# A change to a kernel

A Trainium2 kernel in raw Bass. Each change is traced through the code before it is run; then its result is given, and at the end why.

## The inputs

From the reference program:

~~~python
D_MODEL = 1024
BATCH = 1
SEQ = 512
DEPTH = 2
GRID_W = 64
CTX_LEN = 256
HEAD_DIM = 64
N_Q_HEADS = 8
N_KV_HEADS = 2
GQA_GROUP = N_Q_HEADS // N_KV_HEADS
ATTN_WIDTH = N_Q_HEADS * HEAD_DIM
KV_WIDTH = N_KV_HEADS * HEAD_DIM
CONV_GROUPS = 4
CONV_WIDTH = CONV_GROUPS * 64
CONV_K = 3
FOURIER_GROUPS = 4
FOURIER_GROUP_DIM = 64
FOURIER_WIDTH = FOURIER_GROUPS * FOURIER_GROUP_DIM
N_BRANCHES = 3
D_FF = 4 * D_MODEL
Q_BLOCK = 128
ROPE_THETA = 10000.0
ROPE_HALF = HEAD_DIM // 2
EPS = 1e-6
N_MOD = 6
OFF_B = 0
OFF_C = OFF_B + CONV_WIDTH
OFF_X = OFF_C + CONV_WIDTH
OFF_F = OFF_X + CONV_WIDTH
OFF_Q = OFF_F + FOURIER_WIDTH
OFF_K = OFF_Q + ATTN_WIDTH
OFF_V = OFF_K + KV_WIDTH
OFF_G = OFF_V + KV_WIDTH
IN_WIDTH = OFF_G + N_BRANCHES * D_MODEL
N_EVEN = (DEPTH + 1) // 2
N_ODD = DEPTH // 2
CONF_WIDTH = D_MODEL // 2
CONF_KERNEL = 31
LRU_WIDTH = D_MODEL // 2
LRU_HEADS = 8
LRU_HEAD_DIM = LRU_WIDTH // LRU_HEADS
LRU_CONV = 4
LRU_C = 8.0
AB_OUT = CONF_WIDTH + LRU_WIDTH
def setup_inputs(seed=0):
    out = dict(first_inputs(seed))
    for name, value in second_inputs(seed + 1).items():
        if name != "x":
            out[name + "_2"] = value
    return out
def setup_inputs(seed=0):
    import zlib
    import numpy as np
    out = dict(_drawn_inputs(seed))
    spreads = {}
    factors = {'ctx': 2.874,
     'g_q': 8.0,
     'g_k': 8.0,
     'conf_ln_b_2': 3.896,
     'lru_b_a_2': 22.341,
     'lru_b_x_2': 8.0}
    for name, (base, spread) in spreads.items():
        noise = np.random.default_rng([zlib.crc32(name.encode()), seed]).standard_normal(out[name].shape)
        drawn = base * np.exp(spread * noise) if base else spread * noise
        out[name] = __import__('jax').numpy.asarray(drawn.astype(out[name].dtype))
    for name, factor in factors.items():
        out[name] = (out[name] * factor).astype(out[name].dtype)
    return out
~~~

## The kernel

This version passes the check below. Parts that the changes do not touch are left out, as marked.

~~~python
from contextlib import ExitStack
import numpy as np
import concourse.bass as bass
from concourse import mybir
F32 = mybir.dt.float32
F32R = mybir.dt.float32r
ALU = mybir.AluOpType
ACT = mybir.ActivationFunctionType
AX_X = mybir.AxisListType.X
P = 128
D = 1024
KB = D // P
SEQ = 512
CTX = 256
DEPTH = 2
HEAD = 64
N_HEADS = 8
N_MOD = 6
FF = 4096
FF2 = 2816
EPS = 1e-6
R = 4
TILE = KB * P
LEAD = 3
FFN_GROUPS = ((0, 8), (8, 8), (16, 6))
FFN_TILES = sum(2 * n + KB for _, n in FFN_GROUPS)
KT_ALL = (SEQ + CTX) // P
Z_B, Z_C, Z_X, Z_F, Z_Q, Z_K = 0, 2, 4, 6, 8, 12
FIRST = 2 * KB
FIRST_IN_RING = {10: 0, 11: 1, 12: 2, 13: 3}
HALF_GROUPS = {(0, "ctx"): (0, 8, 16), (0, "main"): (1, 0, 0), (1, "main"): (1, 0, 0)}
MOD_STEPS = tuple((i, k, s) for i in range(N_MOD) for k in range(KB) for s in range(2 if i < 2 else 1))
MOD_AT = tuple(u for u in range(60) for _ in range(2 if u % 16 == 4 else 1))
MOD_BUFFERS = 3
assert len(MOD_STEPS) == len(MOD_AT)
def mod_last(i, k):
    return max(n for n, (a, b, _) in enumerate(MOD_STEPS) if (a, b) == (i, k))
SHIFT = 96
FRONT = (Z_F, Z_F + 1, Z_K, Z_Q, "dft", Z_Q + 1, "mix", Z_Q + 2, Z_Q + 3,
         Z_C, Z_X, Z_B, Z_C + 1, Z_X + 1, Z_B + 1, Z_K + 1)
HEAD_BLOCKS = (Z_K, Z_Q, Z_Q + 1, Z_Q + 2, Z_Q + 3)
M_ORDER = (6, 7, 0, 1, 2, 3, 4, 5)
CONF_WIDTH = 31
QK_ORDER = (0, 4, 1, 5, 2, 6, 3, 7)
WARM, WARM_MIXED, WARM_POST = (4, 2, 8), (0, 2, 11), (2, 2, 11)
PE_TAPS = tuple(range(1, 17))
# ... lines 47 to 52 stand in the diff
    return 2 if stream == "main" else 1
def fill_tiles(layer, stream):
    of, g0, n = HALF_GROUPS[layer, stream]
    out = []
    for i in range(16):
        out.append(("gate", i))
        for g in range(g0 + n * i // 16, g0 + n * (i + 1) // 16):
            out += [("mod", 2 * g), ("mod", 2 * g + 1)]
        if i % 4 == 3:
            out.append(("branch", i // 4))
    return out
def vector_columns():
    cols, at = {}, 0
    for name, n in (
        ("c", 8), ("c_ctx", 8), ("b_mod0", 48), ("b_mod1", 48),
        ("g1_0", 8), ("g1_1", 8), ("g2_0", 8), ("g2_1", 8),
        ("w_conv0", 6), ("w_conv1", 6), ("gq0", 1), ("gq1", 1), ("gk0", 1), ("gk1", 1),
        ("pre_mix0", 8), ("pre_mix1", 8), ("post_mix0", 8), ("post_mix1", 8),
        ("pre_ffn0", 8), ("pre_ffn1", 8), ("post_ffn0", 8), ("post_ffn1", 8),
        ("ab_b", 16), ("conf_w", 31 * 4), ("conf_b", 4), ("ln_g", 4), ("ln_b", 4),
        ("lru_w", 16), ("lru_b", 4), ("lru_ba", 4), ("lru_bx", 4), ("lru_lam", 4),
        ("ml_b", 16), ("ml_bg", 1), ("head_g", 8),
    ):
        cols[name] = (at, n)
        at += n
    return cols, at
VCOL, N_VCOL = vector_columns()
def plan():
    steps, at = [], 0
    def add(kind, n, layer=0, stream="main"):
        nonlocal at
        steps.append((kind, layer, stream, at))
        at += n
    def block(layer, stream):
        if (layer, stream) == (0, "main"):
            add("norm1", 0, layer, stream)
            add("roots", 0, 1, "ctx")
        add("front", 15 + mix_tiles(stream), layer, stream)
        add("attn", len(fill_tiles(layer, stream)), layer, stream)
        add("merge", 12, layer, stream)
        add("w_o", 8, layer, stream)
        if (layer, stream) == (0, "ctx"):
# ... lines 95 to 97 left out
    add("mod", FIRST)
    add("norm1", 0, 0, "ctx")
    block(0, "ctx")
    block(0, "main")
    add("kv_norm1", 2, 1, "main")
    block(1, "main")
# ... lines 104 to 117 left out
    return steps, at
def stream_tiles(w):
# ... lines 120 to 123 left out
    def dft():
# ... lines 125 to 127 left out
        for i, fn in enumerate((np.cos, np.sin)):
# ... lines 129 to 144 left out
    def fill(layer, stream):
        w_in, of = w["w_in"][layer], HALF_GROUPS[layer, stream][0]
        for kind, i in fill_tiles(layer, stream):
            if kind == "gate":
                cols(w_in, 14 * P + i % 2 * D + M_ORDER[i // 2] * P, 1)
            elif kind == "mod":
                part = w["w_mod"][of][i % 2 * 512:(i % 2 + 1) * 512, i // 2 * 256:(i // 2 + 1) * 256]
# ... lines 152 to 156 left out
    def lru_gates():
        t = np.zeros((P, 2, 4, P), np.float32)
        for i, name in enumerate(("lru_w_a_2", "lru_w_x_2")):
# ... lines 160 to 173 left out
    for kind, layer, stream, at in plan()[0]:
        assert at == len(out), (kind, at, len(out))
        if kind == "mod":
# ... lines 177 to 179 left out
        elif kind == "front":
            for block in FRONT:
                if block == "dft":
                    dft()
                elif block == "mix":
                    mix(SEQ if stream == "main" else CTX)
                else:
                    cols(w["w_in"][layer], block * P, 1)
        elif kind == "kv_norm1":
            cols(w["w_in"][layer], 12 * P, 2)
        elif kind == "attn":
# ... lines 191 to 287 left out
class Counts:
    def __init__(self):
        self.n, self.i, self.per, self.at = {}, None, {}, {}
    def now(self, sem, more=0):
        n = self.n.get(id(sem), 0) + more
        if self.i is not None and id(sem) in self.per:
# ... lines 294 to 296 left out
    def next(self, sem, n=1):
# ... lines 298 to 302 left out
    def leave(self, turns):
        for k, n in self.n.items():
            one = n - self.at.get(k, 0)
            assert one == self.per.get(k, 0), ("increments of one turn", one, self.per.get(k, 0))
            self.n[k] = self.at.get(k, 0) + turns * one
        self.i, self.per = None, {}
def build(nc, ws, vecs, mats, ropes, x_in, ctx_in, bv_in, out, upto=None):
    steps, n_tiles = plan()
    if upto is not None:
        n_tiles = steps[upto][3]
        steps = steps[:upto]
    with ExitStack() as stack:
        def sb(name, shape, dt=F32):
            return stack.enter_context(nc.sbuf_tensor(name, shape, dt))
        def sem(name):
            return stack.enter_context(nc.semaphore(name))
        raw = sb("raw", [P, R, TILE])
        w_hi = sb("w_hi", [P, R, TILE], F32R)
        w_lo = sb("w_lo", [P, R, TILE], F32R)
# ... lines 322 to 332 left out
        mod = sb("mod", [P, DEPTH, N_MOD * KB, 2])
# ... lines 334 to 385 left out
        w_hi_ready = sem("w_hi_ready")
        w_ready = sem("w_ready")
# ... lines 388 to 450 left out
        s_ln_rstd = sem("ln_rstd_ready")
        s_ln_spread = sem("ln_rstd_spread")
        s_ln = sem("ln_scaled")
        s_conf_hi = sem("conformer_upper")
        s_conf_lo = sem("conformer_lower")
        s_mix_sq = sem("mixed_squares_ready")
        s_mix_sum = sem("mixed_squares_added")
        s_h_sq = sem("residual_squares_ready")
        s_h_sum = sem("residual_squares_added")
        s_h_spread = sem("deferred_rstd_spread")
        s_h_rstd = sem("deferred_rstd_ready")
        s_scaled = sem("first_tiles_scaled")
        s_v_first = sem("first_values_ready")
        s_act = sem("activated")
        s_lam = sem("decay_ready")
        s_row = sem("gate_rows_ready")
        s_col = sem("gate_columns_ready")
        s_row_at = [sem(f"row_at_all_partitions{i}") for i in range(2)]
        s_gated = sem("numerator_gated")
        s_diag = sem("diagonal_ready")
        s_thr = sem("threshold_ready")
        s_normed = sem("head_normed")
        s_qk_hi = sem("qk_upper_ready")
        s_prod = sem("weights_ready")
        s_prod_hi = sem("weights_upper_ready")
        s_den = sem("denominator_ready")
        s_den_sq = sem("denominator_squared")
        s_total = sem("head_total_ready")
        s_acc = sem("squares_summed")
        s_rstd = sem("rstd_ready")
        s_rspread = sem("rstd_spread")
        s_first_in = [sem(f"first_mod_weights_loaded{t}") for t in range(FIRST)]
        s_first = sem("first_mod_weights_multiplied")
        s_first_rows = sem("first_mod_rows_copied")
        s_first_cols = sem("first_mod_columns_ready")
        s_xc_sq = sem("ctx_squares_ready")
        s_first_shift = sem("first_shift_ready")
        s_x_sq = sem("x_squares_ready")
        s_x_added = sem("x_squares_added")
        s_x_sum = sem("x_squares_summed")
        s_x_root = sem("x_roots_ready")
        s_mod_cols = sem("mod_columns_ready")
# ... lines 493 to 498 stand in the diff
            return SEQ if stream == "main" else CTX
        def x_of(stream):
            return x if stream == "main" else xc
        def first_row(i, half):
            return ring[:, 2 * i + half, :]
        def first_rows(i):
            return z[:, 8 + 2 * i:10 + 2 * i, :]
        def two_blocks(buf, b):
            return buf[:, b:b + 2, :].rearrange("p a b -> p (a b)")
        def first_tile(t):
            if t < R:
                return raw[:, t, :]
            if t < 2 * R:
                return two_blocks(x, 2 * (t - R))
            if t in FIRST_IN_RING:
                return raw[:, FIRST_IN_RING[t], :]
            return two_blocks(z, {8: 0, 9: 2, 14: 4, 15: 6}[t])
        def first_columns(i):
            return bank[2 + i][:, 0:2 * KB].rearrange("p (j s) -> p j s", s=2)
        bias_rows, bias_columns = scr[0:8, 1, 0:P], bank[2][:, 2 * KB:2 * KB + 8]
        xc_squares = z[:, 12:16, :].rearrange("p a b -> p (a b)")
        x_total = z[:, 0:2, CTX:]
        def x_square(k):
            return x_total if k == 0 else z[:, 2 + 2 * (k % 2):4 + 2 * (k % 2), CTX:]
        def summed(kind, layer, stream):
            return kind in ("roots", "norm2", "post_mix", "post_ffn") or (kind, layer) == ("pre_mix", 0)
        def first_roots(stream):
            return small[:, 56:60] if stream == "main" else small[:, 60:64]
        first_main = first_roots("main")
        CTX_BLOCKS = {**{56 + k: (k,) for k in range(6)}, 62: (6, 7)}
        CTX_LOWS = {**{57 + k: (k,) for k in range(5)}, 62: (5, 6), 63: (7,)}
        def ctx_normed(k):
            return z[:, k // 2 % 2, k % 2 * CTX:(k % 2 + 1) * CTX]
        def ctx_shift(k):
            return mod[:, 1, k:k + 1, 1:2].rearrange("p a b -> p (a b)")
        CTX_K, ctx_k_square = Z_B, z[:, Z_B + 1, :CTX]
        def summed_at(kind, layer, stream):
            return 0 if (kind, layer, stream) == ("roots", 0, "ctx") else 2
        root_cols, rstd_cols = small[:, 48:52], small[:, 52:56]
        def halves(ap):
            return ap.rearrange("p (g m) -> p g m", g=2)
        def by_parity(ap):
# ... lines 541 to 546 left out
        class Fill:
            def __init__(self, layer, stream, first, shares):
                self.first, self.T, self.layer, self.of = first, length(stream), layer, HALF_GROUPS[layer, stream][0]
                self.tiles = fill_tiles(layer, stream)
# ... lines 551 to 556 left out
                for t, (kind, i) in enumerate(self.tiles):
                    if kind != "mod" or i % 2 == 0:
                        self.job.append(len(self.reader))
                        for _ in range(4 if kind == "branch" else 1):
# ... lines 561 to 567 left out
                    if kind == "mod" and i % 2:
# ... lines 569 to 571 left out
                cost = {"gate": 8 * 3 * self.T, "branch": 8 * 3 * self.T, "mod": 8 * 256}
                total = sum(cost[kind] for kind, _ in self.tiles)
                self.ends, at = [0], 0
                for t, (kind, _) in enumerate(self.tiles):
                    for k in range(8):
                        at += cost[kind] / 8
                        while len(self.ends) < shares and at >= total * len(self.ends) / shares:
# ... lines 579 to 587 left out
        def shares(stream):
            return (5, 7) if stream == "main" else (3, 3)
        def fill_of(layer, stream, first):
            pro, per = shares(stream)
            return Fill(layer, stream, first, pro + per * N_HEADS)
        def branch_read(fl, pair_):
            t = fl.tiles.index(("branch", pair_))
            return fl.reader[fl.job[t] + 3][1]
        def rows_read(fl, half):
            t = fl.tiles.index(("mod", 2 * half))
            return fl.reader[fl.job[t]][1]
        def gate_read(fl, i):
            t = fl.tiles.index(("gate", i))
            return fl.reader[fl.job[t]][1]
        def fill_bank(h, i):
            job = 1 + 3 * h + (0 if h == 7 else i)
            return bank[2][:, :] if job % 2 else ring[:, 3, :]
        def turned_bank(h):
            return bank[2][:, :] if 3 * h % 2 else ring[:, 3, :]
        def head_root(n, w):
            return small[:, 8 * (n % 3):8 * (n % 3) + w]
        def head_rstd(n, w):
            return small[:, 24 + 8 * (n % 3):24 + 8 * (n % 3) + w]
        h_rstd = z[:, 10, :]
        def deferred(kind, layer):
            return 1 if kind == "ml_in" else 2 * layer
        scaled_before = (0, 2, 6)
        def projected(u):
            return scr[:, 0, :] if u == 0 else z[:, QK_ORDER[u - 1], :] if u < 9 else z[:, 15, :]
        def renormed(k):
            return z[:, (8, 9, 11)[k % 3], :]
        def first_raw(u):
            return z[:, 12 + u, :]
        def square_at(k, first, last=None):
            return scr[:, 2 if k == first else 3 if k == last else k % 2, :]
        def mod_weights(tile):
            b = 10 + 2 * (tile % MOD_BUFFERS)
            return z[:, b:b + 2, :].rearrange("p a b -> p (a b)")
        def mod_products(i, s):
            b = 2 + 2 * (2 * (i % 2) + s)
            return z[:, b:b + 2, :].rearrange("p a b -> p (a b)")
        def mod_sums(i):
# ... lines 630 to 635 stand in the diff
            turns = n // size
            turn[0] = None
            if first + turns * size + LEAD > n_tiles:
                turns -= 1
            if turns > 1:
                with eng.Fori(0, turns, 1) as i:
                    C.enter(i, per or {})
                    turn[0] = i
                    for u in range(size):
                        body(first + u, u, i * size)
                    C.leave(turns)
                turn[0] = None
            else:
                turns = 0
            for u in range(turns * size, n):
                body(first + u, u, 0)
        def at(ap, block, off):
            if isinstance(off, int):
                return ap[:, block, :]
            return ap[:, bass.ds(off + block, 1), :].rearrange("p o n -> p (o n)")
        @block.sync
        def _(sp):
            sp.dma_start(vec[:, :], vecs).then_inc(s_vec, 16)
            for t in range(FIRST):
                if t in FIRST_IN_RING:
                    sp.wait_ge(s_first, FIRST_IN_RING[t] + 1)
                sp.dma_start(first_tile(t), ws[t]).then_inc(s_first_in[t], 16)
                if t == R - 1:
                    sp.dma_start(mat[:, :], mats).then_inc(s_mat, 16)
                if t == 2 * R - 1:
                    sp.dma_start(xc[:, :, :], ctx_in.rearrange("(k p) t -> p k t", p=P)).then_inc(s_ctx, 16)
                    sp.dma_start(bias_rows, bv_in.rearrange("o (h p) -> (o h) p", p=P)).then_inc(s_bv, 16)
            for u, t in enumerate(FIRST_IN_RING):
                sp.wait_ge(s_first, t + 1)
                sp.dma_start(raw[:, u, :], ws[FIRST + u]).then_inc(loaded[u], 16)
            sp.dma_start(x[:, :, :], x_in.rearrange("(k p) t -> p k t", p=P)).then_inc(s_in, 16)
            def load(t, at_index, after):
                sp.wait_ge(w_ready, after)
                sp.dma_start(raw[:, t % R, :], at_index).then_inc(loaded[t % R], 16)
            def loads(a, b):
                with sp.Fori(0, (b - a) // R, 1) as i:
                    for u in range(R):
                        sp.wait_ge(w_ready, i * R + (a + u - R + 1))
                        sp.dma_start(raw[:, u, :], ws[bass.ds(i * R + (a + u), 1)].rearrange("o p n -> (o p) n"))\
                            .then_inc(loaded[u], 16)
            def mod_load(tile):
                if tile >= MOD_BUFFERS:
                    sp.wait_ge(s_mod_read, mod_last(*divmod(tile - MOD_BUFFERS, KB)) + 1)
                sp.dma_start(mod_weights(tile), ws[n_tiles + tile]).then_inc(s_mod_in[tile % MOD_BUFFERS], 16)
            mid = -(-ff_main // R) * R
            end = mid + 64
            loads(FIRST + R, mid)
            for t in range(mid, end):
                load(t, ws[t], t - R + 1)
                for tile in range(N_MOD * KB):
                    before = MOD_AT[mod_last(*divmod(tile - MOD_BUFFERS, KB))] if tile >= MOD_BUFFERS else -LEAD - R
                    if t == max(mid, ff_main + before + LEAD + R):
                        mod_load(tile)
            last = n_tiles // R * R
            loads(end, last)
            for t in range(last, n_tiles):
                load(t, ws[t], t - R + 1)
            for k in range(KB):
# ... lines 699 to 704 stand in the diff
            def split(c, off=0):
                t = c + LEAD
                if isinstance(off, int) and t >= n_tiles:
                    return
                act.wait_ge(loaded[t % R], off * (16 // R) + 16 * ((t - FIRST) // R + 1))
                act.wait_ge(tile_done, off + (t + 1))
                nc.scalar.activation(w_hi[:, t % R, :], raw[:, t % R, :], ACT.Copy).then_inc(w_hi_ready, 1)
            def done(c, off=0):
                act.wait_ge(tile_done, off + (c + 1 + R))
            def begun(at_tile):
                act.wait_ge(post, at_tile + R)
            def squares(src, n, T, residual=False):
                for k in range(n):
                    if residual:
                        act.wait_ge(s_x, C.next(s_x))
                    if k >= 2:
                        act.wait_ge(ss_ready, C.next(ss_ready))
                    nc.scalar.activation(scr[:, k % 2, :T], src(k), ACT.Square).then_inc(sq_ready, 1)
                act.wait_ge(ss_ready, C.next(ss_ready, min(n, 2)))
            def root(ps, T, count):
                nc.scalar.activation(scr[:, 2, :T], ps[:, :T], ACT.Sqrt, bias=eps[:, 0:1], scale=1.0 / count)\
                    .then_inc(root_ready, 1)
            def upper(n, src, dst, bias=None, then=None):
                for k in range(n):
                    if k == 4 and then:
                        then()
                    act.wait_ge(t_ready, C.next(t_ready))
                    if bias is None:
                        nc.scalar.activation(dst(k), src(k), ACT.Copy).then_inc(hi_ready, 1)
                    else:
                        nc.scalar.activation(dst(k), src(k), ACT.Identity, bias=bias(k)).then_inc(hi_ready, 1)
            def column_roots(T, cols=root_cols):
                n = T // P
                nc.scalar.activation(cols[:, 0:n].rearrange("p (a b) -> p a b", b=1), banks[:, 0:n, 0:1], ACT.Sqrt,
                                     bias=eps[:, 0:1], scale=1.0 / D).then_inc(root_ready, 1)
            def root_table():
                nc.scalar.activation(unused_root[:, :], eps[:, 0:1], ACT.Sqrt)
            def gain_norm(first, is_summed):
                begun(first)
                if is_summed:
                    act.wait_ge(ss_ready, C.next(ss_ready))
                else:
# ... lines 747 to 758 left out
            def col(name, i, off):
                at0 = VCOL[name][0] + i
                return vec[:, at0:at0 + 1] if isinstance(off, int) else vec[:, bass.ds(off + at0, 1)]
            def ab(first):
# ... lines 763 to 777 left out
                def lru_gates(c):
# ... lines 779 to 790 left out
                    act.sem_inc(post, 1)
# ... lines 792 to 815 left out
                def tap_tile(n):
                    split(first + n)
                    act.wait_ge(post, first + n + R)
                    act.sem_inc(post, 1)
# ... lines 820 to 936 left out
            def ml_in(first):
# ... lines 938 to 955 left out
                def parts(k):
                    upper(1, lambda _: renormed(k), lambda _: y_hi[:, k, :])
# ... lines 958 to 1075 left out
            def norm(layer, stream, first, part):
                T, src, s = length(stream), x_of(stream), int(stream == "ctx")
# ... lines 1078 to 1080 left out
                if (layer, stream, part) == (0, "ctx", 0):
# ... lines 1082 to 1087 left out
                upper(KB, lambda k: scr[:, k % 4, :T], lambda k: h_hi[:, k, :T],
                      lambda k: mod[:, layer, part * KB + k, s:s + 1],
                      (lambda: split(first - LEAD + 2)) if (layer, stream, part) == (0, "ctx", 0) else None)
            def first_mod(first):
# ... lines 1092 to 1100 left out
                column_roots(CTX, first_roots("ctx"))
# ... lines 1102 to 1146 left out
            def front(layer, stream, first):
                T, nf = length(stream), mix_tiles(stream)
                def z_tile(c, block):
                    split(c)
                    done(c)
                    nc.scalar.activation(z[:, block, :T], ring[:, c % R, :T], ACT.Copy).then_inc(evac, 1)
# ... lines 1153 to 1189 left out
            def attention(layer, stream, first):
# ... lines 1191 to 1194 left out
                def fill(i):
                    for t, k in fl.share(i):
# ... lines 1197 to 1210 left out
                        elif kind == "mod" and n % 2:
# ... lines 1212 to 1309 left out
            def ff(layer, stream, first):
# ... lines 1311 to 1321 left out
                for u in range(64):
                    body(first + u, u, 0)
                    for k in CTX_BLOCKS.get(u, ()):
                        if k == 0:
                            done(first + 55)
                        upper(1, lambda _: ctx_normed(k), lambda _: h_hi[:, k, :CTX], lambda _: ctx_shift(k))
# ... lines 1328 to 1339 left out
            def kv_tail():
                head_roots(0, CTX, C.now(ss_ready))
                v_upper("ctx")
                C.next(ss_ready)
            act.sem_inc(w_hi_ready, FIRST)
# ... lines 1345 to 1352 left out
            for n, (kind, layer, stream, first) in enumerate(steps):
                if kind == "mod":
# ... lines 1355 to 1366 left out
                elif kind == "attn":
# ... lines 1368 to 1391 left out
        @block.tensor
        def _(pe):
# ... lines 1394 to 1398 left out
            def ready(c, off=0):
                pe.wait_ge(w_ready, off + (c + 1))
                pe.wait_ge(post, off + (c + 1))
            def w(c, k, n=P):
                return w_hi[:, c % R, k * n:(k + 1) * n], w_lo[:, c % R, k * n:(k + 1) * n]
            def product(c, T, a_hi, a_lo, blocks=range(KB), o=None, last=True, first_k=0, before=None):
                o = ring[:, c % R, :T] if o is None else o
                for n, k in enumerate(blocks):
# ... lines 1407 to 1426 left out
            def keep_warm(first, n):
                pe.wait_ge(post, first + 2)
                for _ in range(n):
# ... lines 1430 to 1529 left out
            def kv_tail(first):
# ... lines 1531 to 1536 left out
                v_turned("ctx", first + R)
                C.next(lo_ready)
            def front(layer, stream, first):
# ... lines 1540 to 1566 left out
                for parity in range(2):
                    at0 = parity * 2 * nkt
                    c = first + 6 + at0 // per
                    if at0 % per == 0:
                        ready(c)
                    for fb in range(2):
                        for idx in range(2 * nkt):
# ... lines 1574 to 1576 left out
                            m = three(bank[fb][:, parity * half:(parity + 1) * half], y_hi[:, b, a], y_lo[:, b, a],
                                      *w(c, at0 % per + idx, half), idx == 0, idx == 2 * nkt - 1)
# ... lines 1579 to 1604 left out
            def attention(layer, stream, first):
# ... lines 1606 to 1622 left out
                def fill(i):
                    for t, k in fl.share(i):
                        (kind, n), c, job = fl.tiles[t], first + t, fl.job[t]
                        if k == 0:
                            pe.wait_ge(w_ready, c + 1)
# ... lines 1628 to 1641 left out
                        else:
                            if (n % 2, k) == (0, 0):
                                bank_free(job)
                            weights = (w_hi, w_lo)[k % 2][:, c % R, k // 2 * 256:(k // 2 + 1) * 256]
# ... lines 1646 to 1756 left out
            def merge(stream, first):
# ... lines 1758 to 1765 left out
                for j in range(4):
                    c = first + KB + j
                    ready(c)
                    for i, o in enumerate((ring[:, c % R, :T], bank[j][:, :T])):
# ... lines 1770 to 1820 left out
            def ab(first):
# ... lines 1822 to 1842 left out
                for b in range(4):
                    pe.wait_ge(s_ci_lo, b + 1)
                    for n, back in enumerate(PE_TAPS):
# ... lines 1846 to 1918 left out
            def four_abreast(first):
                k0 = C.now(lo_ready)
                C.next(lo_ready, KB)
                def block(u, k):
# ... lines 1923 to 1928 left out
                for k in range(KB - 2):
                    pe.wait_ge(lo_ready, k0 + k + 1)
                    for u in range(4):
                        block(u, k)
                pe.wait_ge(lo_ready, k0 + KB)
                for u in range(4):
                    block(u, KB - 2)
                    block(u, KB - 1)
# ... lines 1937 to 1975 left out
            def mlstm(first):
# ... lines 1977 to 1986 left out
                def fill(h, steps):
                    for s in steps:
                        t, k = 2 * h + s // 8, s % 8
                        c, gate = first + t, t % 2 or h == 7
                        if k == 0:
                            pe.wait_ge(w_ready, c + 1)
# ... lines 1993 to 2105 left out
            pe.sem_inc(tile_done, FIRST + R)
            for kind, layer, stream, first in steps:
                if kind == "mod":
# ... lines 2109 to 2117 left out
                    last_norm(first, ring[:, 0, :] if layer else bank[0])
                elif kind in ("norm2", "pre_mix"):
                    column_norm(first, length(stream), 1 if kind == "norm2" else FF_SQUARES, bank[0], stream == "ctx")
                elif kind == "post_mix":
                    mixed_norm(layer, first)
                elif kind == "front":
                    front(layer, stream, first)
                elif kind == "kv_norm1":
                    kv_norm1(first)
                elif kind == "attn":
                    attention(layer, stream, first)
                elif kind == "merge":
                    merge(stream, first)
                elif kind == "w_o":
                    w_o(length(stream), first)
                elif kind == "ab":
                    ab(first)
                elif kind == "mix_out":
                    for c in range(first + (2 if layer else 4), first + KB):
                        ready(c)
                        product(c, SEQ, y_hi, y_lo)
                elif kind == "ffn":
                    ffn(layer, first)
                elif kind == "ml_in":
                    ml_in(first)
                elif kind == "mlstm":
                    mlstm(first)
                elif kind == "ff":
                    ff(layer, stream, first)
        @block.vector
        def _(dve):
            C = Counts()
            def step(ins, sem=dve_own):
                ins.then_inc(sem, 1)
                dve.wait_ge(sem, C.next(sem))
            def issue(ins, sem=dve_own):
                ins.then_inc(sem, 1)
                return C.next(sem)
            def posted():
                dve.sem_inc(post, 1)
                C.next(post)
            def done(c, off=0):
# ... lines 2160 to 2168 stand in the diff
                nc.vector.tensor_tensor(w_lo[:, u, :], raw[:, u, :], f(w_hi[:, u, :]), ALU.subtract).then_inc(w_ready, 1)
            def lower(n, src, dst, hi, bias=None, before=None):
                if before:
                    before(0)
                for k in range(n):
                    if before and k + 1 < n:
                        before(k + 1)
                    dve.wait_ge(hi_ready, C.next(hi_ready))
                    step(nc.vector.scalar_tensor_tensor(dst(k), src(k), bias(k) if bias else 0.0, f(hi(k)),
                                                   ALU.add, ALU.subtract), lo_ready)
            def both(src, hi, lo):
                step(nc.vector.tensor_copy(hi, src))
                step(nc.vector.tensor_tensor(lo, src, f(hi), ALU.subtract), lo_ready)
            def norm(layer, stream, part):
                T, src, s = length(stream), x_of(stream), int(stream == "ctx")
                normed_parts(T, src, lambda k: gain[:, layer, part // 3, s, k:k + 1],
                             lambda k: mod[:, layer, part * KB + k, s:s + 1], None if part else first_main if (layer, stream) == (0, "main") else first_roots(stream),
                             None if part or (layer, stream) != (0, "ctx") else first_shift)
            def column_rstd(T, kept=None, between=None):
                if kept is None:
                    dve.wait_ge(root_ready, C.next(root_ready))
                elif kept is first_main:
                    dve.wait_ge(s_x_spread, 1)
                    return
                else:
                    dve.wait_ge(root_ready, C.now(root_ready))
                roots = root_cols if kept is None else kept
                nc.vector.reciprocal(rstd_cols[:, :T // P], roots[:, :T // P]).then_inc(s_rstd, 1)
                C.next(s_rstd)
                if between:
                    between()
                dve.wait_ge(s_rspread, C.next(s_rspread))
            def first_shift(k):
                if k == 2:
                    first_row_copied(0)
                    lower_w(FIRST - LEAD)
                    first_added(0)
                    dve.sem_inc(s_first_shift, 1)
                    lower_w(FIRST - LEAD + 1)
                if k == 7:
                    lower_w(FIRST - LEAD + 2)
            def normed_parts(T, src, gain_of, shift_of=None, kept=None, shift_made=None):
# ... lines 2211 to 2214 left out
                for k in range(KB + lag):
# ... lines 2216 to 2225 left out
                    if k >= lag:
                        n = k - lag
                        dve.wait_ge(hi_ready, C.next(hi_ready))
                        nc.vector.scalar_tensor_tensor(h_lo[:, n, :T], scr[:, n % 4, :T], shift_of(n) if shift_of else 0.0,
                                                       f(h_hi[:, n, :T]), ALU.add, ALU.subtract).then_inc(lo_ready, 1)
# ... lines 2231 to 2240 left out
            def squares_done():
                dve.sem_inc(s_acc, 1)
            def xc_square_sum():
                dve.wait_ge(s_xc_sq, KB)
                n = 2 * SEQ
                while n >= CTX:
# ... lines 2247 to 2253 left out
            def first_added(i):
                dve.wait_ge(s_first_cols, 2 - i)
                bias = vec[:, VCOL["b_mod0"][0] + i * KB:VCOL["b_mod0"][0] + (i + 1) * KB]
                step(nc.vector.tensor_tensor(mod[:, 0, i * KB:(i + 1) * KB, :], first_columns(i),
                                             bias.rearrange("p (j o) -> p j o", o=1).to_broadcast([P, KB, 2]), ALU.add))
            def x_add(h):
# ... lines 2260 to 2264 left out
                else:
                    dve.wait_ge(s_x_sq, 1)
                    dve.sem_inc(s_x_added, 1)
                nc.vector.tensor_tensor(x_total, x_total, x_square(h), ALU.add).then_inc(s_x_added, 1)
            def gains(layer, half, conditions=2):
                sc, g = (3 * half + 1) * KB, VCOL[f"g{half + 1}_{layer}"][0]
                for s in range(conditions):
                    step(nc.vector.scalar_tensor_tensor(gain[:, layer, half, s, :], mod[:, layer, sc:sc + KB, s],
# ... lines 2273 to 2277 left out
            def v_lower(stream):
# ... lines 2279 to 2281 left out
                step(nc.vector.tensor_tensor(v_lo[:, kt:kt + T // P, :, 0:HEAD].rearrange("p k g d -> p (k g) d"),
                                             bank[3][:, :T].rearrange("p (k d) -> p k d", d=HEAD),
                                             f(v_hi[:, kt:kt + T // P, :, 0:HEAD].rearrange("p k g d -> p (k g) d")),
                                             ALU.subtract), lo_ready)
# ... lines 2286 to 2289 left out
            def head_normed(n, T, main, block=None):
                b = z[:, HEAD_BLOCKS[n] if block is None else block, :T]
# ... lines 2292 to 2298 left out
            def key_parts(stream, block=Z_K):
# ... lines 2300 to 2302 left out
                step(nc.vector.tensor_copy(y_hi[:, 0, :T], z[:, block, :T]))
                step(nc.vector.tensor_tensor(y_lo[:, 0, :T], z[:, block, :T], f(y_hi[:, 0, :T]), ALU.subtract))
# ... lines 2305 to 2309 left out
            def kv_norm1(first):
                lower_w(first)
                normed_parts(SEQ, x, lambda k: gain[:, 1, 0, 0, k:k + 1], lambda k: mod[:, 1, k:k + 1, 0:1].rearrange("p a b -> p (a b)"))
# ... lines 2313 to 2315 left out
            def kv_tail():
                head_rstds(0, CTX)
                v_lower("ctx")
                head_normed(0, CTX, False, CTX_K)
                key_parts("ctx", CTX_K)
            def front(layer, stream, first):
                T, nf, main = length(stream), mix_tiles(stream), stream == "main"
                for fb in range(2):
# ... lines 2324 to 2326 left out
                    step(nc.vector.tensor_tensor(z[:, Z_C + fb, T // 2:T], early, late, ALU.subtract))
# ... lines 2328 to 2333 left out
                for tt in range(T // P):
                    dve.wait_ge(hi_ready, C.next(hi_ready))
                    step(nc.vector.tensor_tensor(y_lo[:, 4 + tt, :], bank[tt][:, :], f(y_hi[:, 4 + tt, :]),
                                                 ALU.subtract), lo_ready)
# ... lines 2338 to 2343 left out
                for fb in range(2):
                    dve.wait_ge(hi_ready, C.next(hi_ready))
                    step(nc.vector.tensor_tensor(by_parity(y_lo[:, 2 + fb, :T]), halves(bank[fb][:, :T]),
                                                 by_parity(f(y_hi[:, 2 + fb, :T])), ALU.subtract), lo_ready)
# ... lines 2348 to 2375 left out
                dve.sem_inc(s_free, 1)
# ... lines 2377 to 2390 left out
            def query_parts(h, T):
# ... lines 2392 to 2395 left out
                nc.vector.tensor_tensor(y_lo[0:HEAD, slot, :T], z[s, Z_Q + b, :T], f(y_hi[s, slot, :T]),
                                        ALU.subtract).then_inc(s_q, 1)
                C.next(s_q, 2)
            def attention(layer, stream, first):
# ... lines 2400 to 2424 left out
                def columns(half, job):
                    dve.wait_ge(s_mod_cols, C.next(s_mod_cols))
                    b0 = VCOL[f"b_mod{fl.of}"][0] + 2 * half
                    step(nc.vector.tensor_tensor(mod[:, fl.of, 2 * half:2 * half + 2, :],
# ... lines 2429 to 2431 left out
                    if half in (7, 19):
                        gains(fl.of, half // 12)
# ... lines 2434 to 2440 left out
                def parts():
# ... lines 2442 to 2446 left out
                    nc.vector.tensor_tensor(y_lo[:, b, :T], src, f(y_hi[:, b, :T]), ALU.subtract).then_inc(s_p, 1)
# ... lines 2448 to 2462 left out
                for h in range(N_HEADS):
# ... lines 2464 to 2488 left out
                    if h == N_HEADS - 2:
                        dve.sem_inc(post, len(fl.tiles) - R + 1)
# ... lines 2491 to 2503 left out
                dve.sem_inc(post, R - 1 if main else len(fl.tiles))
# ... lines 2505 to 2509 left out
            def merge(stream, first):
# ... lines 2511 to 2523 left out
                def low(m):
                    dve.wait_ge(hi_ready, C.next(hi_ready))
                    issue(nc.vector.scalar_tensor_tensor(h_lo[:, m, :T], z[:, m, :T], 0.5, f(h_hi[:, m, :T]), ALU.mult,
                                                         ALU.subtract), lo_ready)
# ... lines 2528 to 2531 left out
                dve.sem_inc(s_free, 1)
# ... lines 2533 to 2544 left out
            def residual(c, m, off, m_off, layer, stream, part):
                T, xs, s = length(stream), x_of(stream), int(stream == "ctx")
                done(c, off)
                g = part * KB + m
                g = mod[:, layer, g, s:s + 1] if isinstance(m_off, int) else \
                    mod[:, layer, bass.ds(m_off + g, 1), s:s + 1].rearrange("p o n -> p (o n)")
# ... lines 2551 to 2562 left out
            def ff(layer, stream, first):
                T = length(stream)
                def mod_step(u):
# ... lines 2566 to 2581 left out
                    if u == 50:
                        dve.wait_ge(root_ready, C.now(root_ready))
                        nc.vector.reciprocal(rstd_cols[:, :CTX // P], first_roots("ctx")[:, :CTX // P]).then_inc(s_rstd, 1)
# ... lines 2585 to 2598 left out
                def ctx_low(k):
                    dve.wait_ge(hi_ready, C.next(hi_ready))
                    issue(nc.vector.scalar_tensor_tensor(h_lo[:, k, :CTX], ctx_normed(k), ctx_shift(k), f(h_hi[:, k, :CTX]),
                                                         ALU.add, ALU.subtract), lo_ready)
                def mod_added(i):
                    dve.wait_ge(s_chunk_sum, i + 1)
                    b0, n = VCOL["b_mod1"][0] + i * KB, 2 if i < 2 else 1
                    step(nc.vector.tensor_tensor(mod[:, 1, i * KB:(i + 1) * KB, 0:n], mod_sums(i)[:, :, 0:n],
# ... lines 2607 to 2610 left out
                def body(c, u, off, between=None):
# ... lines 2612 to 2615 left out
                    if m < KB:
# ... lines 2617 to 2619 left out
                        step(nc.vector.tensor_tensor(y_lo[:, m, :T], z[:, m % 2, :T], f(y_hi[:, m, :T]),
                                                ALU.subtract), post)
# ... lines 2622 to 2663 left out
            def ab(first):
# ... lines 2665 to 2680 left out
                def recurrent_lower(b):
                    dve.wait_ge(s_rec_hi, b + 1)
                    nc.vector.tensor_tensor(y_lo[:, 4 + b, :], xv[:, b, :], f(y_hi[:, 4 + b, :]), ALU.subtract)\
# ... lines 2684 to 2688 left out
                def conv_input_lower(b):
                    dve.wait_ge(s_ci_hi, b + 1)
                    nc.vector.tensor_tensor(cin_lo[:, b, PAD:], z[:, b, :], f(cin_hi[:, b, PAD:]), ALU.subtract)\
# ... lines 2692 to 2727 left out
                def lru_lower(b):
                    dve.wait_ge(s_lru_hi, b + 1)
                    nc.vector.tensor_tensor(y_lo[:, 4 + b, :], xv[:, b, :], f(y_hi[:, 4 + b, :]), ALU.subtract)\
# ... lines 2731 to 2816 left out
                for b in range(5):
# ... lines 2818 to 2821 left out
                    if b:
                        dve.wait_ge(s_conf_hi, b)
                        nc.vector.tensor_tensor(y_lo[:, b - 1, :], z[:, 3 + b, :], f(y_hi[:, b - 1, :]), ALU.subtract)\
                            .then_inc(s_conf_lo, 1)
                C.next(post, AB_TILES)
            def residual_parts(i, first, mixed, gain):
                column_rstd(SEQ, between=lambda: lower_w(first))
                for k in range(KB + 2):
# ... lines 2830 to 2832 left out
                    if 1 <= k <= KB:
                        dve.wait_ge(hi_ready, C.next(hi_ready))
                        nc.vector.scalar_tensor_tensor(h_lo[:, k - 1, :], x[:, k - 1, :], v(gain, k - 1),
                                                       f(h_hi[:, k - 1, :]), ALU.mult, ALU.subtract).then_inc(lo_ready, 1)
# ... lines 2837 to 2850 left out
            def ffn(layer, first):
# ... lines 2852 to 2863 left out
                def gated(m, up, last):
# ... lines 2865 to 2869 left out
                    step(nc.vector.tensor_tensor(y_lo[:, m, :], t, f(y_hi[:, m, :]), ALU.subtract), last)
# ... lines 2871 to 2898 left out
            def query_key_parts(h):
# ... lines 2900 to 2902 left out
                issue(nc.vector.tensor_tensor(kv[0:HEAD, b + 1, :], z[s, h // 2, :], f(kv[s, b, :]), ALU.subtract), s_q)
                issue(nc.vector.scalar_tensor_tensor(kv[other, b + 2, :], z[s, 4 + h // 2, :], HEAD ** -0.5,
                                                     f(kv[s, b + 2, :]), ALU.mult, ALU.subtract), s_q)
# ... lines 2906 to 2912 left out
            def ml_in(first):
# ... lines 2914 to 2935 left out
                def low(k):
                    dve.wait_ge(hi_ready, C.next(hi_ready))
                    issue(nc.vector.tensor_tensor(y_lo[:, k, :], renormed(k), f(y_hi[:, k, :]), ALU.subtract), lo_ready)
# ... lines 2939 to 2970 left out
            def gate_rows_made():
# ... lines 2972 to 2974 left out
                step(nc.vector.scalar_tensor_tensor(scr[0:8, 2, :], low[:, 0, :], 0.0, low[:, 1, :],
                                                    ALU.min, ALU.subtract))
                step(nc.vector.tensor_tensor_scan(run, scr[0:8, 2, :], scr[0:8, 3, :], 0.0, ALU.add, ALU.add))
                step(nc.vector.tensor_tensor(xv[0:8, 3, :], g, run, ALU.subtract))
                step(nc.vector.tensor_tensor_scan(scr[0:8, 2, :], scr[0:8, 3, :], xv[0:8, 3, :], 0.0, ALU.add, ALU.max))
                step(nc.vector.tensor_scalar(row[0], scr[0:8, 2, :], -1.0, None, ALU.mult))
                step(nc.vector.scalar_tensor_tensor(row[1], scr[0:8, 2, :], -1.0, run, ALU.mult, ALU.subtract))
                dve.sem_inc(s_row, 1)
            def mlstm(first):
# ... lines 2984 to 2993 left out
                def lower_part(h, n):
# ... lines 2995 to 2997 left out
                    issue(nc.vector.tensor_tensor(kv[:, b + 1, j], scr[:, 2 + k % 2, j], f(kv[:, b, j]), ALU.subtract), s_p)
# ... lines 2999 to 3012 left out
                def v_lower(h):
                    dve.wait_ge(hi_ready, C.next(hi_ready))
                    issue(nc.vector.tensor_tensor(v_parts(h_lo, h), turned_bank(h).rearrange("p (t d) -> p t d", d=P),
                                                  f(v_parts(h_hi, h)), ALU.subtract), s_fill_read)
# ... lines 3017 to 3059 left out
                dve.sem_inc(post, 15)
# ... lines 3061 to 3063 left out
                for n in range(1, N_HEADS + 1):
# ... lines 3065 to 3067 left out
                    issue(nc.vector.tensor_tensor(y_lo[:, n - 1, :], head_out(n - 1), f(y_hi[:, n - 1, :]),
                                                  ALU.subtract), lo_ready)
                    if n == 3:
                        rstds(N_HEADS - 2, N_HEADS)
            dve.sem_inc(post, FIRST + R)
            C.next(post, FIRST + R)
            dve.sem_inc(w_ready, FIRST)
# ... lines 3075 to 3112 left out
            for kind, layer, stream, first in steps:
                if kind == "mod":
# ... lines 3115 to 3118 left out
                elif kind == "norm1" and (layer, stream) == (0, "ctx"):
                    dve.wait_ge(root_ready, C.next(root_ready))
                    norm(0, "ctx", 0)
# ... lines 3122 to 3126 left out
                elif kind == "norm2":
                    if stream == "ctx":
# ... lines 3129 to 3135 left out
                elif kind == "attn":
# ... lines 3137 to 3157 left out
def arrays_of(inputs):
    w = {k: np.asarray(a) for k, a in inputs.items()}
    mats, ropes = shape_tables()
    return {
        "ws": stream_tiles(w), "vecs": vector_table(w), "mats": mats, "ropes": ropes,
        "x_t": np.ascontiguousarray(w["x"][0].T), "ctx_t": np.ascontiguousarray(w["ctx"][0].T),
# ... lines 3164 to 3175 left out
~~~

## The check

Each version is built for the chip and then run in the instruction-level simulator with its race detector on. The run must end, and the outputs must be finite and agree with the reference within bounds. A version can fail by a data race, a semaphore race, a deadlock, NaN or inf, wrong values, a read of memory that it has not written, or a refusal by the build. The simulator fills memory that was never written with NaN and refuses most reads of bytes that still belong to an earlier tile. The race detector takes semaphore waits and drains, with what follows from them, as order. Queue order serves between TensorE's matmuls and transposes, except in the row-tile case below; on another engine it does not order a compute instruction's write after an earlier compute instruction's read, whatever the distance. It also counts as data races, when nothing orders them, two engines on one PSUM bank and 32-partition quadrant, reads included; two matmuls from different row tiles of one tiling mode into one bank and quadrant; and two Pool instructions in which different Q7 cores both read or both write the same 16 partitions, the cores being counted from each operand's start partition. A wait on an engine's compute instruction covers its earlier compute instructions. Most reads of SBUF or PSUM bytes last written under another tensor's name are refused, padding included.

## Change 1, to the kernel above

~~~diff
--- before.py
+++ after.py
@@ -47,6 +47,7 @@
 DVE_TAPS = (0,) + tuple(range(17, CONF_WIDTH))
 PAD = 16
 FF_SQUARES = 7
+POOL_MODS = (1,)
 AB_GATE_TILE = (5, 7, 10, 12)
 AB_LRU, AB_GELU, AB_TAPS, AB_TILES = 8, 13, 17, 25
 def mix_tiles(stream):
@@ -493,6 +494,7 @@
         s_mod_in = [sem(f"mod_weights_loaded{i}") for i in range(MOD_BUFFERS)]
         s_mod_read = sem("mod_weights_used")
         s_chunk_sum = sem("mod_products_summed")
+        s_pool_low = sem("w_lo_ready_by_pool")
         s_out = sem("stored")
         block = stack.enter_context(nc.Block())
         def length(stream):
@@ -630,6 +632,8 @@
             return bank[2 + i % 2][:, 0:2 * KB].rearrange("p (j s) -> p j s", s=2)
         def summed_after(u):
             return [i for i in range(N_MOD) if u == MOD_AT[mod_last(i, KB - 1)] + 2]
+        pool_tiles = [at0 + n for kind, layer, stream, at0 in steps if (kind, layer, stream) == ("attn", 0, "ctx")
+                      for n, (of, i) in enumerate(fill_tiles(layer, stream)) if of == "mod" and i % 2 in POOL_MODS]
         ff_main = next(at0 for kind, layer, stream, at0 in steps if (kind, layer, stream) == ("ff", 0, "main"))
         turn = [None]
         def grouped(eng, n, first, body, C, per=None, size=R):
@@ -699,6 +703,12 @@
                 sp.wait_ge(s_x, 3 * KB + k + 1)
                 sp.dma_start(out[k * P:(k + 1) * P, :], x[:, k, :]).then_inc(s_out, 16)
             sp.wait_ge(s_out, 16 * KB)
+        @block.gpsimd
+        def _(pool):
+            for n, t in enumerate(pool_tiles):
+                pool.wait_ge(w_hi_ready, t + 1)
+                nc.gpsimd.tensor_tensor(w_lo[:, t % R, :], raw[:, t % R, :], w_hi[:, t % R, :].bitcast(F32), ALU.subtract)\
+                    .then_inc(s_pool_low, 1)
         @block.scalar
         def _(act):
             C = Counts()
@@ -2160,9 +2170,16 @@
                 dve.wait_ge(tile_done, off + (c + 1 + R))
             def f(ap):
                 return ap.bitcast(F32)
+            pool_read = [0]
             def lower_w(c, off=0):
                 t = c + LEAD
                 if isinstance(off, int) and t >= n_tiles:
+                    return
+                while pool_read[0] < len(pool_tiles) and pool_tiles[pool_read[0]] < t:
+                    pool_read[0] += 1
+                    dve.wait_ge(s_pool_low, pool_read[0])
+                    dve.sem_inc(w_ready, 1)
+                if t in pool_tiles:
                     return
                 u = t % R
                 dve.wait_ge(w_hi_ready, off + (t + 1))
~~~

### Trace

1. The diff by hunk.
 - `POOL_MODS = (1,)` is a new constant.
 - `s_pool_low` is a new semaphore.
 - `pool_tiles` lists the odd `mod` tiles of step `("attn", 0, "ctx")`.
 - A new `@block.gpsimd` program reads `raw` and `w_hi`, writes `w_lo` in slot `t % R`, and increments `s_pool_low`.
 - `lower_w` on the Vector engine gains a `while` that waits on `s_pool_low` and increments `w_ready` by one. It also returns early for pool tiles.

2. Which tiles. `HALF_GROUPS[(0, "ctx")] = (0, 8, 16)`, so turn i of `fill_tiles` yields gate i, mod 2(8+i), mod 2(8+i)+1, and a branch after i = 3, 7, 11 and 15. That is 16 + 32 + 4 = 52 tiles. Pool tiles sit at n = 2, 5, 8, 11, then 15 and so on; the last is n = 50, followed by the branch at 51. No two are adjacent, and there are 16. The comprehension unpacks `(of, i)` as kind and index, so `of == "mod"` and `i % 2 == 1` mean what they say.

3. Is the Pool operand form legal? All three operands are SBUF tiles of 128 partitions and 1024 four-byte elements, with no PSUM. The Trainium skill's GPSIMD page lists `tensor_tensor` on Pool as ordinary elementwise work in fp32, each core on its own 16 partitions. The operand dtypes are those of the Vector instruction it replaces. Nothing printed makes this a refusal. Successive Pool instructions read no Pool result, so the stale-core hazard between them does not arise.

4. Are the bytes that Pool reads ready? For tile t, `split` waits on `loaded[t % R]` and `tile_done >= t + 1`, then writes `w_hi` and increments `w_hi_ready`. Pool waits for `w_hi_ready >= t + 1`. The count starts at `act.sem_inc(w_hi_ready, FIRST)` and rises once per tile, so the value belongs to tile t. The DMA into `raw` and the write of `w_hi` are both behind it.

5. Is `w_lo` slot t % 4 free? The previous tenant is t - 4. `tile_done` starts at FIRST + R, and `tile_done >= t + 1` says that TensorE finished t - 4. Its read followed `w_ready` from the Vector write. Pool inherits that order through the Scalar engine. This closes.

6. Can the next DMA overwrite `raw` under Pool? The load of t + 4 waits for `w_ready >= t + 1`. The increment carrying the count to t + 1 is meant to be the Vector `sem_inc`, after `dve.wait_ge(s_pool_low, n)`. If counts arrive in tile order, Pool is done. The next write of the same `w_lo` slot, for t + 4, is also behind that wait. The premise of tile order is tested in step 9.

7. Does a pool tile stay pending outside attention? The last one, n = 50, is signalled when `lower_w` handles n = 51, whose c is first + 48. Later calls, register offsets included, find `pool_read[0] == 16`. Calls from earlier steps have t below the first pool tile. The `while` therefore never lands inside a `Fori`. Totals also agree: one `w_ready` per tile, 16 of them moved.

8. Can the later signal deadlock? The count for tile t used to be raised at `lower_w(t - 3)` and is now raised at `lower_w(t - 2)`. The increment precedes that call's own wait for `w_hi_ready`. Pool needs only the copy of t, which needs t - 4 finished, so no cycle follows from the helpers. The body of Vector `attention` that places the calls between waits is left out (lines 2400 to 2503). The lead remains two tiles, so the printed lines show no cycle.

9. Are the increments of `w_ready` in order? Take first + n with n = 5, FIRST and earlier tiles being one fixed base:
 - `lower_w` for n = 4 issues `nc.vector.tensor_tensor(w_lo...)` with `.then_inc(w_ready, 1)`. It fires on completion.
 - `lower_w` for n = 5 returns.
 - `lower_w` for n = 6 executes `dve.wait_ge(s_pool_low, 2)` and then `dve.sem_inc(w_ready, 1)`.
 The bare increment is a sequencer action. The Trainium skill's PSUM page states that such an increment after an engine instruction can fire while that instruction is in flight, since the sequencer waits for dispatch, not completion.

10. Does the wait on `s_pool_low` cover the subtraction of n = 4? Its chain is Pool n = 5, then `w_hi_ready` for n = 5, then `tile_done` for n = 1. None of these needs the Vector write of n = 4. Pool may even finish first. TensorE waits `w_ready >= c + 1` for n = 4, a value that either the subtraction's own increment or the bare one can then supply, unless something between the calls waits for the subtraction. If the bare one supplies it, `w_lo` of n = 4 is read while being written. The DMA load behind it has the same exposure.

11. Could something between the calls close this? A `step(...)` on the Vector engine between `lower_w` of n = 4 and n = 6 would wait for a later own instruction, and so cover the subtraction. `columns` holds such a `step`, and the head work holds others. Shares: gates cost 6144 each, mods 2048, branches 6144, total 188416 over 27 shares, about 6978 per share. The calls for n = 4, 5, 6 fall at c = 0-based 1, 2, 3, that is modE, modO, gate; two mods cost 4096, so three such calls can fall in one share. Whether a `step` always falls between is in left-out lines. The helper itself puts no such wait, and neither the early return nor the `while` adds one.

12. A look at ports: Pool and a two-input Vector instruction share the read interface, which only delays one of them. It does not alter order or values, though a delayed subtraction widens the window of step 10.

13. Weighing. Values, slots, counts and operands check out. The weak place is `dve.sem_inc(w_ready, 1)` directly behind an engine increment of the same semaphore, unordered unless unseen steps intervene at all 16 places. The forecast is a semaphore race on `w_ready`, with the data race on `w_lo` as its consequence. If it passes instead, the riskiest access is TensorE's read of `w_lo` for the tile before a pool tile, closed only by an own-engine wait in the omitted attention body.

Verdict before the run: it fails with a semaphore race (chance of passing: 45 in 100).

### Result

The version failed with a semaphore race.

~~~text
SemaphoreRace: DVE (I-19793) increments semaphore 110:w_ready from 40 to 41 and is not ordered after SP (I-25596)'s wait for it >= 40, which can be met by DVE (I-19791) (incremented it to 40) and also by this update: on hardware the wait may pass after either.
~~~

## Trying a fix

Steps 9 and 10 found it: DVE I-19791 raises `w_ready` to 40, the bare I-19793 to 41 for pool tile 40 (n = 8), and SP's wait for 40 accepts either. The bare increment must follow completion of earlier subtractions; its helper serves every pool tile.

~~~diff
--- before.py
+++ after.py
@@ -2179,4 +2179,5 @@
                     pool_read[0] += 1
                     dve.wait_ge(s_pool_low, pool_read[0])
+                    dve.wait_ge(w_ready, pool_tiles[pool_read[0] - 1])
                     dve.sem_inc(w_ready, 1)
                 if t in pool_tiles:
~~~

Before pool tile p is signalled, `w_ready` counts exactly p tiles, so the new wait needs every earlier subtraction complete and the bare increment cannot serve their readers. Only Vector increments this semaphore, and those increments are already issued, so the wait cannot block itself. The remaining risk is a fault the race hid, such as a cycle in the left-out attention body from the later signal; the counts make success more likely. Chance of passing: 86 in 100.

The patched version passed the check.

The run confirms that ordering each bare increment behind the earlier subtractions cures the fault; the patched version was not run on a chip. All Pool work is kept. What is given up is overlap: the Vector engine waits for its earlier subtraction before it goes on. That only Vector increments `w_ready` holds in the printed lines; for the omitted ones the forecast guessed. The printed code shows no other bare increment behind a subtraction that needs mending.

## Why change 1 failed

The rule that decides the case is that an increment which a wait did not count, and which could meet it in place of one that it counted, must be ordered after the wait, or after the increments that the wait counted. The message applies it, and the Trainium skill's PSUM page agrees that a sequencer increment after an engine instruction can fire while that instruction is in flight.

Before the change, each tile's count in `lower_w` came from its own subtraction, in order on one engine. A chip would be exposed (not run).

The trace in hindsight. The forecast was right. Steps 9 and 10 decided it. They worked the pair at n = 5, whereas the reported one is at n = 8. Step 10 put TensorE first and the DMA load second; the reported waiter is SP.

One sentence of step 7 is false: it says that calls from earlier steps have t below the first Pool tile. `front` covers tiles 16 to 31, so the call for c = 31 has t = 34, which is the first Pool tile. That call only returns early, since the `while` needs a Pool tile strictly below t, so the step's conclusion stands.

Step 5 speaks of "the Vector write" of the previous tenant. For n = 15 that tenant is n = 11, a Pool tile, whose `w_ready` count follows the wait on `s_pool_low`; n = 28 and n = 41 follow Pool tiles in the same way. The slot is free all the same.

Steps 8 and 11 rested on the omitted Vector `attention` body. The failure settles the doubt of step 11 for one place: no own-engine wait covered the subtraction there. The pass of the patched version settles the deadlock doubt of step 8 in the simulator only.

To carry over. When part of an in-order completion count is moved to a bare `sem_inc` on behalf of another engine, check that the bare increment is ordered after the issuing engine's own earlier increments of the same semaphore, or after the waits that those increments serve, and not only after the other engine's work. Here a wait on the semaphore itself gives that order.
